# A change to a kernel

A Trainium2 kernel in raw Bass. Each change is traced through the code before it is run; then its result is given, and at the end why.

## The inputs

From the reference program:

~~~python
D_MODEL = 2048
BATCH = 1
SEQ = 256
DEPTH = 2
DEC_BATCH = 1
DEC_SEQ = 64
PAST_LEN = 512
CHUNK = 64
QBLOCK = 128
HEAD_DIM = 64
MIX_WIDTH = D_MODEL
GROUP_WIDTH = MIX_WIDTH // 4
A_HEADS = GROUP_WIDTH // HEAD_DIM
A_KV_HEADS = 2
A_WINDOW = 128
A_WIN_CHUNKS = A_WINDOW // CHUNK
B_HEADS = 4
B_QK_DIM = 64
B_V_DIM = GROUP_WIDTH // B_HEADS
C_HEADS = 8
C_Q_RANK = 384
C_KV_RANK = 128
C_NOPE = 64
C_ROPE = 32
C_V_DIM = GROUP_WIDTH // C_HEADS
ROPE_THETA = 10000.0
D_HEADS = 8
D_HEAD_DIM = GROUP_WIDTH // D_HEADS
D_FF = 4 * D_MODEL
PLE_DIM = 256
NORM_EPS = 1e-6
NEG = -1e30
IN_SPLITS = (A_HEADS * HEAD_DIM, A_KV_HEADS * HEAD_DIM, A_KV_HEADS * HEAD_DIM,
             B_HEADS * 2 * B_QK_DIM, B_HEADS * 2 * B_QK_DIM, B_HEADS * B_V_DIM,
             C_Q_RANK, C_KV_RANK, C_ROPE,
             D_HEADS * D_HEAD_DIM, D_HEADS * D_HEAD_DIM, D_HEADS * D_HEAD_DIM, D_HEADS)
IN_WIDTH = sum(IN_SPLITS)
kernel_name = 'hybrid_stream_encoder_step'
~~~

## The kernel

This version passes the check below. Parts that the changes do not touch are left out, as marked.

~~~python
import concourse.bass as bass
from concourse import mybir
from contextlib import ExitStack
DM, SEQ, DSEQ, PAST, DEPTH = 2048, 256, 64, 512, 2
TOK = SEQ + DSEQ
CHUNK, WINDOW = 64, 128
HD = 64
ROPE, CQR, CKVR = 32, 384, 128
FF, PLE = 8192, 256
EPS = 1e-6
NEG = -1e30
KB = DM // 128
UK = 2
RING = 4
FG = FF // DM
W_A, W_B, W_CL, W_CR, W_D, W_F = 0, 768, 2304, 2816, 2848, 4384
CEXT, DEXT = HD + ROPE, HD + 2
KEYS = PAST + DSEQ
ALLK = KEYS + SEQ
# ... lines 20 to 30 left out
MAPS = 4
def items_of(group):
    return [((0, 1), 0, 128), ((2, 3), 128, 128)] if group == "B" else [((m,), m * HD, HD) for m in range(MAPS)]
ITEMS = [(j, maps, col, w) for j, g in enumerate(GROUPS) for maps, col, w in items_of(g)]
N_ITEMS = len(ITEMS)
N_MAPS = MAPS * len(GROUPS)
def build(nc, I, O):
    f32 = mybir.dt.float32
    ALU, ACT, AX = mybir.AluOpType, mybir.ActivationFunctionType, mybir.AxisListType
# ... lines 40 to 52 stand in the diff
        gains = sb("gains", [128, 3, KB])
        ones = sb("ones", [128, 128])
        eps = sb("eps", [128, 1])
# ... lines 56 to 71 stand in the diff
        fcum = sb("fcum", [128, 7, 8])
        fsm = sb("fsm", [128, 8, 24])
        mx = sb("mx", [128, N_MAPS, 3])
        sums = sb("sums", [128, N_MAPS, 3])
        sm = sb("sm", [128, N_MAPS, 3])
# ... lines 77 to 92 stand in the diff
        ident = table[:, T_ID:T_ID + 128]
        tri = table[:, T_TRI:T_TRI + 128]
# ... lines 95 to 98 left out
            return vec[:, VOFF[name]:VOFF[name] + w]
        raw_loaded = [sem(f"raw_loaded{i}") for i in range(RING)]
# ... lines 101 to 109 stand in the diff
        inv_ready = sem("inv_ready")
        sig_in = sem("sig_in")
        sig_ready = sem("sig_ready")
# ... lines 113 to 140 left out
        hid_copied = sem("hid_copied")
# ... lines 142 to 147 left out
        pleT_copied = sem("pleT_copied")
# ... lines 149 to 151 left out
        x_loaded = sem("x_loaded")
        x_full = sem("x_full")
# ... lines 154 to 165 stand in the diff
        SLOPE_A = [2.0 ** -(h + 1) for h in range(8)]
        SLOPE_B = [2.0 ** -(2 * (h + 1)) for h in range(4)]
# ... lines 168 to 183 left out
        PREP_BASE, _t = {}, [0, 0]
# ... lines 185 to 226 left out
        def values(j, col, w, t):
            g, hh = GROUPS[j], j % 2
            if g == "C":
                return vtok[:, t, col:col + w]
            if t < 4:
                return vtok[:, t, 0:HD] if g == "A" else vtok[:, t, col:col + w]
            tile = {4: 2, 5: 0, 6: 1}[t]
            if g == "A":
                return proj[:, tile, 640 + hh * HD:640 + (hh + 1) * HD]
# ... lines 236 to 252 stand in the diff
            sp.dma_start(arena[0:DSEQ, 0:DM], I["x_sample"][0, :, :]).then_inc(x_loaded, 16)
            with sp.Fori(0, DEPTH) as l:
                w_in = I["w_in"]
                chunk(l, 0, w_in, 0, W_A, 512, 2)
                chunk(l, 2, w_in, 0, W_A + 512, 256, 4)
                for c in range(3):
                    chunk(l, 3 + 2 * c, w_in, 0, W_B + 512 * c, 512, 2)
                chunk(l, 9, w_in, 0, W_CL, 512, 2)
                load(l, 11, 0, 16 * 32, w_in[l, :, W_CR:W_D].rearrange("(a p) n -> p a n", p=128))
                load(l, 11, 1, 16 * 8, w_in[l, :, W_F:W_F + 8].rearrange("(a p) n -> p a n", p=128))
                for hh in range(2):
                    for half in range(2):
                        c0 = hh * 384 + half * 192
                        load(l, 11, 2 + 3 * hh + half, 576,
                             I["c_wq_up"][l, :, c0:c0 + 192].rearrange("(a p) n -> p a n", p=128))
# ... lines 268 to 284 stand in the diff
                             hid[:, :, :].rearrange("p a b -> p (a b)")[:, tile * DM:(tile + 1) * DM]).then_inc(x_loaded, 16)
            sp.wait_ge(y_copied, 12)
            sp.dma_start(O["y_sample"][0, :, :], arena[0:DSEQ, 0:DM]).then_inc(x_loaded, 16)
            sp.wait_ge(x_loaded, 96)
# ... lines 289 to 291 left out
        def _(pool):
            def hold(s, value):
                pool.wait_ge(s, value)
# ... lines 295 to 307 stand in the diff
                with nc.allow_non_contiguous_dma("feature-major gains"):
                    for i, name in enumerate(("g_mix", "g_mlp", "g_ple")):
                        pool.dma_start(gains[:, i, :], I[name][l, :].rearrange("(a p) -> p a", p=128)).then_inc(vec_loaded, 16)
                pool.dma_start(flog[:, 0:4, :], I["cache_d_logf"][l, 0, :, :].rearrange("(t p) h -> p t h", p=128))\
                    .then_inc(fc_loaded, 16)
                def loads(j):
# ... lines 314 to 316 left out
                    if g == "A":
                        pool.dma_start(kcache[:, 3, 0:HD], I["cache_a_k"][l, 0, :, hh, :]).then_inc(kc_loaded, 16)
                    elif g in "BD":
                        src = (I["cache_b_k"][l, 0].rearrange("(t p) h c d -> p t (h c d)", p=128) if g == "B"
                               else I["cache_d_k"][l, 0].rearrange("(t p) h d -> p t (h d)", p=128))
                        pool.dma_start(kcache[:, :, :], src[:, :, hh * 256:(hh + 1) * 256]).then_inc(kc_loaded, 16)
                    elif hh == 0:
                        pool.dma_start(kcache[:, :, 0:CKVR], I["cache_c_kv"][l, 0].rearrange("(t p) d -> p t d", p=128))\
                            .then_inc(kc_loaded, 16)
                        pool.dma_start(kcache[:, :, CKVR:CKVR + ROPE],
                                       I["cache_c_krope"][l, 0].rearrange("(t p) d -> p t d", p=128)).then_inc(kc_loaded, 16)
                    hold(job_out, l * 8 + j + 1)
                    if g == "A":
                        pool.dma_start(vtok[:, 3, 0:HD], I["cache_a_v"][l, 0, :, hh, :]).then_inc(vc_loaded, 16)
                    elif g in "BD":
                        src = (I["cache_b_v"][l, 0].rearrange("(t p) h d -> p t (h d)", p=128) if g == "B"
                               else I["cache_d_v"][l, 0].rearrange("(t p) h d -> p t (h d)", p=128))
                        pool.dma_start(vtok[:, 0:4, :], src[:, :, hh * 256:(hh + 1) * 256]).then_inc(vc_loaded, 16)
                def store(dst, src):
                    pool.dma_start(dst, src).then_inc(stored, 16)
# ... lines 337 to 341 left out
                def stored_group(n):
                    pool.wait_ge(stored, 16 * (l * N_STORED + STORED[n]))
                    pool.sem_inc(proj_free, 1)
# ... lines 345 to 372 left out
                loads(7)
                stored_group(3)
# ... lines 375 to 380 stand in the diff
        VC = [1, 2, 3, 4, 4, 4, 5, 6]
        @block.tensor
        def _(pe):
            mm = nc.tensor.matmul
            def hold(s, value):
                pe.wait_ge(s, value)
                pe.sem_inc(pe_passed, 1)
# ... lines 388 to 410 stand in the diff
            def w_in_chunk(l, c, no, first=False):
                n0, units, nk, ncol, _ = c
                half = no % 2
# ... lines 414 to 420 stand in the diff
                            wv = w[:, 0:16 * n].rearrange("p (a n) -> p a n", a=16)
                            for k in range(nk):
                                last = mm(ps[:, 4 * half + t, 32 * u:32 * u + n], xg[:, k * TOK + t * 128:k * TOK + t * 128 + 128],
                                          wv[:, k, :], start=(k == 0), stop=(k == nk - 1))
                        else:
                            wv = w[:, 0:nk * ncol].rearrange("p (a n) -> p a n", a=nk)
                            for k in range(nk):
                                kk = u * nk + k
# ... lines 429 to 432 left out
                    last.then_inc(unit_used, 1)
            def tr(out, in_):
                return nc.tensor.transpose(out, in_, ident[0:in_.shape[0], 0:in_.shape[0]])
            def prep(l, j):
                g = GROUPS[j] if j != "lat" else None
                for i, (what, m) in enumerate(PREP[j]):
# ... lines 439 to 442 left out
                    if what in ("q", "cq", "kn", "ckvn"):
                        src = {"q": lambda t: query_src(j, m, t), "kn": lambda t: new_key_src(j, m, t),
# ... lines 445 to 448 left out
                        tr(ps[0:w, b, o:o + 128], src(0)[:, :])
                        tr(ps[0:w, b, o + 128:o + 256], src(1)[:, :])
                        s = 0 if o else 256
                        tr(ps[0:w, b, s:s + DSEQ], src(2)[0:DSEQ, :]).then_inc(prep_full, 1)
                    else:
                        for t in range(3 if g == "A" else 0, 4):
                            src = kcache[:, t, 0:CKVR] if what == "ckvc" else cached_key_src(j, m, t)
                            last = tr(ps[0:src.shape[1], b, t * 128:(t + 1) * 128], src)
# ... lines 457 to 463 stand in the diff
                if hh:
                    hold(hid_copied, l * 16 + 2 * j)
                w = [unit(l, 11, 2 + 3 * hh + i)[:, 0:576].rearrange("p (a n) -> p a n", a=3) for i in range(2)]
                for t in range(3):
                    for i in range(2):
                        for k in range(3):
                            last = mm(ps[:, t, i * 192:(i + 1) * 192], cqT[:, k * TOK + t * 128:k * TOK + t * 128 + 128],
# ... lines 471 to 473 left out
                    else:
                        last.then_inc(unit_used, 2)
# ... lines 476 to 485 left out
                last.then_inc(unit_used, 1)
# ... lines 487 to 564 left out
            for k in range(KB):
# ... lines 566 to 569 left out
                tr(ps[:, k % 8, 256:TOK], arena[0:DSEQ, k * 128:(k + 1) * 128]).then_inc(x_full, 1)
            pe.sem_inc(unit_used, RING)
            with pe.Fori(0, DEPTH) as l:
                hold(half_free, l * CHUNKS + 2)
                for g in "ABCD":
# ... lines 575 to 591 left out
                    if g == "D":
# ... lines 593 to 595 left out
                        for tiles in ([0, 1, 2, 3, 4], [5, 6]):
                            for n, t in enumerate(tiles):
                                rows = DSEQ if t == 4 else 128
# ... lines 599 to 602 left out
                    for j in [jj for jj, gg in enumerate(GROUPS) if gg == g]:
                        if g == "C":
                            latents(l, j)
                        if j % 2 or g in "CD":
                            if g != "C":
                                hold(hid_copied, l * 16 + 2 * j)
# ... lines 609 to 613 left out
                        prep(l, j)
                        attention(l, j)
# ... lines 616 to 632 stand in the diff
                for fb in range(2):
                    for t, o, n in ((0, 0, 128), (1, 128, 128), (2, 256, DSEQ)):
                        last = tr(ps[:, 4 + fb, o:o + n], otmp[0:n, t, fb * 128:(fb + 1) * 128])
                last.then_inc(pleT_full, 1)
# ... lines 637 to 651 stand in the diff
                        rms_feature(l, 2, 1)
            hold(half_free, DEPTH * CHUNKS + 2)
# ... lines 654 to 672 left out
        def sq_views(name):
            out, at = [], 0
# ... lines 675 to 678 left out
        def prep_target(j, what, m, b):
# ... lines 680 to 686 left out
            if what == "q":
                return qT[0:K, m, :], ps[0:K, b, 0:TOK]
            if what == "kn":
                return kT[0:K, m, PAST:ALLK], ps[0:K, b, 0:TOK]
            k0 = PAST - cached_keys(GROUPS[j])
            return kT[0:K, m, k0:PAST], ps[0:K, b, k0:PAST]
        def scale_of(g):
            return CEXT ** -0.5 if g == "C" else HD ** -0.5
# ... lines 695 to 704 stand in the diff
            def norm(l, name):
                n = l * N_NORM + NORM[name] + 1
                for (src, t, h, w, _), dst in zip(norm_views(name), sq_views(name)):
                    last = A(dst, src, ACT.Square)
# ... lines 709 to 711 left out
                for _, t, h, w, o in norm_views(name):
                    lo, hi = spans.get(w, (o, o))
# ... lines 714 to 717 left out
            def prep(l, j):
                for i in range(0, len(PREP[j]), 2):
                    what, m = PREP[j][i]
                    act.wait_ge(prep_full, l * N_PREP + prep_no(j, i) + 1)
                    dst, src = prep_target(j, what, m, i % 8)
                    A(dst, src, ACT.Copy).then_inc(prep_copied[0], 1)
# ... lines 724 to 739 left out
            def attention(l, j):
# ... lines 741 to 743 left out
                for it in its:
# ... lines 745 to 749 left out
                    A(probT[:, 384:384 + nb * 64], ps[:, 5, 0:nb * 64], ACT.Copy)
                    A(probT[0:DSEQ, 384 + nb * 64:448 + nb * 64], ps[0:DSEQ, 5, nb * 64:nb * 64 + 64], ACT.Copy)\
# ... lines 752 to 755 left out
                for fb in range(2):
# ... lines 757 to 766 stand in the diff
                for j, g in enumerate(GROUPS):
# ... lines 768 to 772 left out
                    if j == 4:
# ... lines 774 to 776 left out
                        A(fsm[:, 2, :], fsm[:, 1, :], ACT.Exp, scale=-1.0).then_inc(fz_act, 1)
# ... lines 778 to 780 left out
                    if g == "C":
                        hh = j - 4
                        for i in range(0, 7, 2):
                            if i < 6:
                                act.wait_ge(lat_full, l * 16 + 8 * hh + 2 + i + 1)
                            else:
                                act.wait_ge(unit_used, l * UNITS + LAT0 + 3 * hh + 3 + RING)
                            b = 3 + i if i < 5 else i - 5
                            src = ps[:, b, :].rearrange("p (m d) -> p m d", m=MAPS)
                            A(kext[:, i, :, 0:HD], src[:, :, 0:HD], ACT.Copy)
                            A(vtok[:, i, :].rearrange("p (m d) -> p m d", m=MAPS), src[:, :, HD:128], ACT.Copy)\
# ... lines 792 to 795 left out
                    if j == 6:
                        act.wait_ge(proj_copied, l * N_WIN + 10)
# ... lines 798 to 819 stand in the diff
            STEPS = 1024
            count = [0]
# ... lines 822 to 828 stand in the diff
            def add(out, a, b):
                return V.tensor_tensor(out, a, b, ALU.add)
            def squares_pass(l, chunks):
# ... lines 832 to 837 stand in the diff
                    if i == 0:
                        dve.wait_ge(proj_free, l * 4 + "ABCD".index(g) + 1)
                    for t in range(3):
                        if t < 2:
                            dve.wait_ge(proj_full, l * 2 * N_WIN + 2 * no + t + 1)
                        else:
                            dve.wait_ge(unit_used, l * UNITS + n0 + units + RING)
# ... lines 845 to 874 left out
            def prep(l, j):
                for i in range(1, len(PREP[j]), 2):
                    what, m = PREP[j][i]
                    dve.wait_ge(prep_full, l * N_PREP + prep_no(j, i) + 1)
                    dst, src = prep_target(j, what, m, i % 8)
                    V.tensor_copy(dst, src).then_inc(prep_copied[1], 1)
            def bias_and_max(l, it):
                j, maps, _, _ = ITEMS[it]
                g, hh = GROUPS[j], j % 2
                for m in maps:
# ... lines 885 to 903 left out
                    if g == "A":
                        sink = v("a_sinks")[:, q:q + 1].broadcast_to([128, 3])
                        done(V.tensor_tensor(mx[:, q, :], mx[:, q, :], sink, ALU.max))
                        V.tensor_tensor(es[:, q, :], sink, mx[:, q, :], ALU.subtract).then_inc(sink_ready, 1)
                    V.tensor_scalar(sm[:, q, :], mx[:, q, :], -scale_of(g), None, ALU.mult).then_inc(shift_ready, 1)
            def attention(l, j):
# ... lines 910 to 912 left out
                for it in its:
# ... lines 914 to 917 left out
                    dve.wait_ge(probs_ready, l * N_MAPS + j * MAPS + maps[-1] + 1)
# ... lines 919 to 935 left out
                    V.tensor_copy(probT[:, 0:384], ps[:, 4, 0:384]).then_inc(probT_copied[1], 1)
# ... lines 937 to 954 left out
            def block_done(l, n0, no, m, units=8):
                if m < 3:
                    dve.wait_ge(bank_full, l * 3 * CHUNKS + 3 * no + m + 1)
                else:
                    dve.wait_ge(unit_used, l * UNITS + n0 + units + RING)
            def add_chunk(l, n0, no, half, blk):
# ... lines 961 to 965 left out
                last.then_inc(half_free, 1)
            V.memset(ps[:, :, :], 0.0).then_inc(x_copied, 1)
            dve.sem_inc(job_out, 1)
            dve.wait_ge(cleared, 1)
            for k in range(KB):
                dve.wait_ge(x_full, k + 1)
                last = V.tensor_copy(x[:, k, :], ps[:, k % 8, 0:TOK])
                if k < KB - 1:
                    last.then_inc(x_copied, 1)
# ... lines 975 to 981 stand in the diff
                dve.wait_ge(vec_loaded, 16 * N_VEC * (l + 1))
                V.tensor_scalar(v("a_sinks"), v("a_sinks"), HD ** 0.5, None, ALU.mult)
                V.tensor_scalar(v("b_gout"), v("b_gout"), vec[:, VOFF["lam_init"] + 1:VOFF["lam_init"] + 2], None, ALU.mult)
                mul(otmp[:, 0, 0:HD], v("b_lq1"), v("b_lk1"))
                done(mul(otmp[:, 0, HD:2 * HD], v("b_lq2"), v("b_lk2")))
# ... lines 987 to 991 left out
                for j, g in enumerate(GROUPS):
# ... lines 993 to 1000 left out
                    if j == 4:
# ... lines 1002 to 1017 left out
                        V.tensor_scalar(d, u, 1.0, 1e-30, ALU.subtract, ALU.add).then_inc(fz_ready, 1)
# ... lines 1019 to 1030 left out
                    if g == "C":
                        hh = j - 4
                        for t in range(3):
                            if t < 2:
                                dve.wait_ge(lat_full, l * 16 + 8 * hh + t + 1)
                            else:
                                dve.wait_ge(unit_used, l * UNITS + LAT0 + 3 * hh + 2 + RING)
                            V.tensor_copy(qext[:, t, :, :], ps[:, t, 0:MAPS * CEXT].rearrange("p (m d) -> p m d", m=MAPS))\
                                .then_inc(lat_copied[1], 1)
                        for i in (1, 3, 5):
                            dve.wait_ge(lat_full, l * 16 + 8 * hh + 2 + i + 1)
                            b = 3 + i if i < 5 else i - 5
                            src = ps[:, b, :].rearrange("p (m d) -> p m d", m=MAPS)
# ... lines 1044 to 1070 left out
                    if g == "D":
# ... lines 1072 to 1078 left out
                        nk = proj[:, :, 512 + hh * 256:768 + hh * 256].rearrange("p t (m d) -> p t m d", m=MAPS)
# ... lines 1080 to 1083 left out
                        V.tensor_scalar(K[:, :, :, HD], fcum[:, :, sel], -(HD ** 0.5), None, ALU.mult)
                        V.memset(K[:, :, :, HD + 1], 1.0)
                        V.memset(Q[:, :, :, HD], 1.0)
                        V.tensor_scalar(Q[:, 0:2, :, HD + 1], fcum[:, 5:7, sel], HD ** 0.5, None, ALU.mult)
                        V.tensor_scalar(Q[:, 2:3, :, HD + 1], fcum[:, 4:5, sel], HD ** 0.5, None, ALU.mult)\
                            .then_inc(ext_ready, 1)
# ... lines 1090 to 1121 stand in the diff
                def finish(b):
                    dve.wait_ge(sig_ready, l * 16 + b + 1)
                    done(mul(plout[:, b, :], t1[:, b % 2, :], plout[:, b, :]))
                    last = add(x[:, b, :], x[:, b, :], plout[:, b, :])
                    if b % 4 == 3:
# ... lines 1127 to 1135 stand in the diff
                dve.wait_ge(half_free, (l + 1) * CHUNKS + 2)
            hflat = hid[:, :, :].rearrange("p a b -> p (a b)")
            for i in range(12):
# ... lines 1139 to 1141 left out
                dst = hflat[:, t * DM + q * 512:t * DM + (q + 1) * 512] if t < 2 else arena[0:DSEQ, q * 512:(q + 1) * 512]
# ... lines 1143 to 1152 left out
def constants():
# ... lines 1154 to 1167 left out
    half = ROPE // 2
    inv = np.float32(10000.0) ** (-np.arange(half, dtype=np.float32) / np.float32(half))
    for tile, first in enumerate((0, 128, PAST)):
# ... lines 1171 to 1175 left out
def kernel(**inputs):
# ... lines 1177 to 1180 left out
    arrays, I, O = {}, {}, {}
    for name, a in {**inputs, **constants()}.items():
        a = np.ascontiguousarray(a)
        arrays[f"in_{name}"] = a
        I[name] = nc.dram_tensor(f"in_{name}", a.shape, mybir.dt.from_np(a.dtype), kind="ExternalInput").ap()
    for name, shape in OUTS:
        O[name] = nc.dram_tensor(f"out_{name}", shape, mybir.dt.float32, kind="ExternalOutput").ap()
# ... lines 1188 to 1190 left out
~~~

## The check

Each version is built for the chip and then run in the instruction-level simulator with its race detector on. The run must end, and the outputs must be finite and agree with the reference within bounds. A version can fail by a data race, a semaphore race, a deadlock, NaN or inf, wrong values, a read of memory that it has not written, or a refusal by the build. The simulator fills memory that was never written with NaN and refuses most reads of bytes that still belong to an earlier tile.

## Change 1, to the kernel above

~~~diff
--- before.py
+++ after.py
@@ -40,13 +40,25 @@
     X = AX.X
     ctx = ExitStack()
     with ctx:
-        def sb(name, shape):
-            return ctx.enter_context(nc.sbuf_tensor(name, shape, f32))
+        f32r = mybir.dt.float32r
+        top = [nc.sbuf_base + (-nc.sbuf_base) % 64]
+        def sb(name, shape, dtype=f32, at=None):
+            words = 1
+            for n in shape[1:]:
+                words *= n
+            if at is None:
+                at = top[0]
+                top[0] += 4 * (words + (-words) % 8)
+            return nc.alloc_sbuf_tensor_at(name, shape, dtype, offset=at)
         def sem(name):
             return ctx.enter_context(nc.semaphore(name))
         x = sb("x", [128, KB, TOK])
+        at = top[0]
         xg = sb("xg", [128, KB * TOK + 64])
+        xhi = sb("xhi", [128, KB, TOK], f32r, at)
+        at = top[0]
         hid = sb("hid", [128, KB, TOK])
+        hhi = sb("hhi", [128, KB, TOK], f32r, at)
         ring = sb("ring", [128, RING, 1024])
         table = sb("table", [128, T_END])
         vec = sb("vec", [128, VW])
@@ -56,16 +68,6 @@
         arena = sb("arena", [128, KB * TOK])
         proj = arena[:, 0:3 * 1544].rearrange("p (t n) -> p t n", t=3)
         plout = arena[:, :].rearrange("p (b n) -> p b n", b=KB)
-        cqT = sb("cqT", [128, 3 * TOK + 64])
-        ckvT = sb("ckvT", [128, ALLK])
-        kT = sb("kT", [128, MAPS, ALLK])
-        qT = sb("qT", [128, MAPS, TOK])
-        kext = sb("kext", [128, 7, MAPS, CEXT])
-        qext = sb("qext", [128, 3, MAPS, CEXT])
-        vtok = sb("vtok", [128, 7, 256])
-        kcache = sb("kcache", [128, 4, 256])
-        prob = sb("prob", [128, 4, 960])
-        probT = sb("probT", [128, 704])
         otok = sb("otok", [128, 3, 256])
         otmp = sb("otmp", [128, 3, 256])
         flog = sb("flog", [128, 7, 8])
@@ -77,16 +79,37 @@
         es = sb("es", [128, 8, 3])
         rinv = sb("rinv", [128, N_MAPS, 3])
         ssq = sb("ssq", [128, 64])
+        root = sb("root", [128, 64])
         rstd = sb("rstd", [128, 64])
         lam = sb("lam", [128, 8])
         rtok = sb("rtok", [128, 3])
         rroot = sb("rroot", [128, TOK])
-        root = sb("root", [128, 64])
         rfeat = sb("rfeat", [128, TOK])
         acc = sb("acc", [128, TOK + 64])
         t0 = sb("t0", [128, 2, TOK])
         t1 = sb("t1", [128, 2, TOK])
-        pleT = sb("pleT", [128, 2, TOK])
+        pleh = sb("pleh", [128, 2, TOK], f32r)
+        plel = sb("plel", [128, 2, TOK], f32r)
+        region = top[0]
+        cqT = sb("cqT", [128, 3 * TOK + 64])
+        ckvT = sb("ckvT", [128, ALLK])
+        kT = sb("kT", [128, MAPS, ALLK])
+        qT = sb("qT", [128, MAPS, TOK])
+        kext = sb("kext", [128, 7, MAPS, CEXT])
+        qext = sb("qext", [128, 3, MAPS, CEXT])
+        vtok = sb("vtok", [128, 7, 256])
+        kcache = sb("kcache", [128, 4, 256])
+        prob = sb("prob", [128, 4, 960])
+        probT = sb("probT", [128, 704])
+        end, top[0] = top[0], region
+        cqT_pad = cqT[:, 3 * TOK:]
+        whi = sb("whi", [128, RING, 1024], f32r)
+        wlo = sb("wlo", [128, RING, 1024], f32r)
+        at = top[0]
+        xlo = sb("xlo", [128, KB, TOK], f32r)
+        htmp = sb("htmp", [128, 2, 4, TOK], f32r, at)
+        hlo = sb("hlo", [128, KB, TOK], f32r)
+        assert max(end, top[0]) <= nc.sbuf_usable_end
         sq = prob[:, :, :].rearrange("p a b -> p (a b)")
         ps = ctx.enter_context(nc.psum_tensor("ps", [128, 8, 512], f32))
         psf = ps[:, :, :].rearrange("p b n -> p (b n)")
@@ -101,9 +124,11 @@
         unit_used = sem("unit_used")
         bank_full = sem("bank_full")
         half_free = sem("half_free")
-        relu_ready = sem("relu_ready")
         hid_ready = sem("hid_ready")
         gained = sem("gained")
+        split_ready = sem("split_ready")
+        hi_ready = sem("hi_ready")
+        lo_ready = sem("lo_ready")
         acc_ready = sem("acc_ready")
         rms_summed = sem("rms_summed")
         rms_ready = sem("rms_ready")
@@ -154,12 +179,14 @@
         x_copied = sem("x_copied")
         y_full = sem("y_full")
         y_copied = sem("y_copied")
+        pad_cleared = sem("pad_cleared")
         cleared = sem("cleared")
         pe_passed = sem("pe_passed")
         pool_passed = sem("pool_passed")
         step = sem("dve_step")
         block = ctx.enter_context(nc.Block())
         UNITS, TAIL0 = 400, 76
+        TAIL = UNITS - TAIL0
         SLOT = UNITS // RING
         CHUNKS = 44
         N_RMS = 2 + FG
@@ -236,17 +263,21 @@
             return proj[:, tile, 1024 + hh * 256 + col:1024 + hh * 256 + col + w]
         @block.sync
         def _(sp):
-            def load(l, q4, u, dst_cols, src):
+            def load(l, q4, u, dst_cols, src, tail=False):
                 s = u % RING
-                sp.wait_ge(unit_used, l * UNITS + 4 * q4 + u + 1)
+                if tail:
+                    sp.wait_ge(lo_ready, l * TAIL + 4 * q4 + u + 1 - TAIL0 - RING)
+                else:
+                    sp.wait_ge(unit_used, l * UNITS + 4 * q4 + u + 1)
                 dst = ring[:, s, 0:dst_cols]
                 if len(src.shape) == 3:
                     dst = dst.rearrange("p (a n) -> p a n", a=src.shape[1])
                 sp.dma_start(dst, src).then_inc(raw_loaded[s], 16)
-            def chunk(l, q4, w, rows, cols, ncol, kb):
+            def chunk(l, q4, w, rows, cols, ncol, kb, tail=False):
                 for u in range(KB // kb):
                     src = w[l, bass.ds(rows + u * kb * 128, kb * 128), bass.ds(cols, ncol)]
-                    load(l, q4, u, kb * ncol, src.rearrange("(a p) n -> p a n", p=128))
+                    load(l, q4, u, kb * ncol, src.rearrange("(a p) n -> p a n", p=128),
+                         tail and u >= RING if tail == "first" else tail)
             for tile in range(2):
                 sp.dma_start(hid[:, :, :].rearrange("p a b -> p (a b)")[:, tile * DM:(tile + 1) * DM],
                              I["x_prompt"][0, tile * 128:(tile + 1) * 128, :]).then_inc(x_loaded, 16)
@@ -268,17 +299,19 @@
                     load(l, 11, 4 + 3 * hh, 512, I["c_wkv_up"][l, :, hh * 512:(hh + 1) * 512])
                 for c in range(3):
                     chunk(l, 13 + 2 * c, w_in, 0, W_D + 512 * c, 512, 2)
-                with sp.Fori(0, 4) as c:
-                    chunk(l, 19 + 2 * c, I["w_out"], 0, 512 * c, 512, 2)
+                chunk(l, 19, I["w_out"], 0, 0, 512, 2, "first")
+                with sp.Fori(1, 4) as c:
+                    chunk(l, 19 + 2 * c, I["w_out"], 0, 512 * c, 512, 2, True)
                 with sp.Fori(0, FG) as g:
                     with sp.Fori(0, 4) as c:
-                        chunk(l, 27 + 16 * g + 2 * c, I["w_up"], 0, DM * g + 512 * c, 512, 2)
+                        chunk(l, 27 + 16 * g + 2 * c, I["w_up"], 0, DM * g + 512 * c, 512, 2, True)
                     with sp.Fori(0, 4) as c:
-                        chunk(l, 35 + 16 * g + 2 * c, I["w_down"], DM * g, 512 * c, 512, 2)
+                        chunk(l, 35 + 16 * g + 2 * c, I["w_down"], DM * g, 512 * c, 512, 2, True)
                 for c in range(4):
-                    load(l, 91, c, 1024, I["w_ple"][l, :, 512 * c:512 * (c + 1)].rearrange("(a p) n -> p a n", p=128))
+                    load(l, 91, c, 1024, I["w_ple"][l, :, 512 * c:512 * (c + 1)].rearrange("(a p) n -> p a n", p=128),
+                         True)
                 with sp.Fori(0, 4) as c:
-                    chunk(l, 92 + 2 * c, I["w_ple_gate"], 0, 512 * c, 512, 2)
+                    chunk(l, 92 + 2 * c, I["w_ple_gate"], 0, 512 * c, 512, 2, True)
             for tile in range(2):
                 sp.wait_ge(y_copied, 4 * (tile + 1))
                 sp.dma_start(O["y_prompt"][0, tile * 128:(tile + 1) * 128, :],
@@ -295,13 +328,14 @@
                 pool.sem_inc(pool_passed, 1)
             pool.dma_start(table[:, :], I["table"]).then_inc(table_loaded, 16)
             pool.sem_inc(proj_free, 1)
-            for t, val in ((ones[:, :], 1.0), (eps[:, :], EPS), (xg[:, KB * TOK:], 0.0), (cqT[:, 3 * TOK:], 0.0),
+            for t, val in ((ones[:, :], 1.0), (eps[:, :], EPS), (xg[:, KB * TOK:], 0.0),
                            (acc[:, TOK:], 0.0), (mx[:, :, :], 0.0), (flog[:, :, :], 0.0)):
                 nc.gpsimd.memset(t, val)
             nc.gpsimd.memset(sums[:, :, :], 1.0).then_inc(cleared, 1)
             with pool.Fori(0, DEPTH) as l:
                 hold(job_out, l * 8 + 1)
-                hold(gained, l * 48 + 1)
+                hold(half_free, l * CHUNKS + 2)
+                nc.gpsimd.memset(cqT_pad, 0.0).then_inc(pad_cleared, 1)
                 for name, w in VECS:
                     src = I[name][l, :] if name != "lam_init" else I["lam_init"][l, :]
                     pool.dma_start(vec[:, VOFF[name]:VOFF[name] + w], src.partition_broadcast(128)).then_inc(vec_loaded, 16)
@@ -375,6 +409,11 @@
                 hold(job_out, l * 8 + 9)
                 pool.dma_start(otmp[:, 0:2, :], I["p_prompt"][l, 0].rearrange("(t p) n -> p t n", p=128)).then_inc(ple_loaded, 16)
                 pool.dma_start(otmp[0:DSEQ, 2, :], I["p_sample"][l, 0]).then_inc(ple_loaded, 16)
+                with pool.Fori(0, TAIL // RING) as u4:
+                    for s in range(RING):
+                        hold(hi_ready, l * TAIL + RING * u4 + s + 1)
+                        nc.gpsimd.tensor_tensor(wlo[:, s, :], ring[:, s, :], whi[:, s, :].bitcast(f32), ALU.subtract)\
+                            .then_inc(lo_ready, 1)
             hold(stored, 16 * N_STORED * DEPTH)
         N_VEC = len(VECS) + 3
         KC = [1, 2, 3, 4, 6, 6, 7, 8]
@@ -388,23 +427,34 @@
             def unit(l, q4, u):
                 hold(raw_loaded[u % RING], 16 * (l * SLOT + q4 + u // RING + 1))
                 return ring[:, u % RING, :]
-            def gemm_chunk(l, q4, half, chunk_no, units, nk, src, before_unit=None, before_last=None):
+            def tail_unit(l, q4, u):
+                hold(lo_ready, l * TAIL + 4 * q4 + u + 1 - TAIL0)
+                return [w[:, u % RING, :].rearrange("p (a n) -> p a n", a=UK) for w in (whi, wlo)]
+            def product(out, w, k, m, x2, start, stop):
+                (hi, lo), (xh, xl), cols = w, x2, slice(m * 128, (m + 1) * 128)
+                mm(out, lo[:, k, cols], xh, start=start, stop=False)
+                mm(out, hi[:, k, cols], xl, start=False, stop=False)
+                return mm(out, hi[:, k, cols], xh, start=False, stop=stop)
+            def gemm_chunk(l, q4, half, chunk_no, src, before_unit=None, before_last=None):
+                units, nk = KB // UK, UK
                 hold(half_free, l * CHUNKS + chunk_no + 1)
                 for u in range(units):
-                    w = unit(l, q4, u).rearrange("p (a n) -> p a n", a=nk)
+                    w = tail_unit(l, q4, u)
                     if before_unit:
                         before_unit(u)
                     for m in range(4):
                         if m == 3 and u == 0 and before_last:
                             before_last()
                         for k in range(nk):
-                            last = mm(ps[:, 4 * half + m, 0:TOK], w[:, k, m * 128:(m + 1) * 128], src(u * nk + k),
-                                      start=(u == 0 and k == 0), stop=(u == units - 1 and k == nk - 1))
+                            last = product(ps[:, 4 * half + m, 0:TOK], w, k, m, src(u * nk + k),
+                                           u == 0 and k == 0, u == units - 1 and k == nk - 1)
                         if u == units - 1 and m < 3:
                             last.then_inc(bank_full, 1)
                     last.then_inc(unit_used, 1)
-            def xg_block(k):
-                return xg[:, k * TOK:(k + 1) * TOK]
+            def x_block(k):
+                return xhi[:, k, :], xlo[:, k, :]
+            def hid_block(k):
+                return hhi[:, k, :], hlo[:, k, :]
             def rms_feature(l, p, half):
                 hold(acc_ready, l * 3 + p + 1)
                 mm(ps[:, 4 * half + 3, 0:TOK], ones[:, :], acc[:, 0:TOK], start=True, stop=True).then_inc(rms_summed, 1)
@@ -414,7 +464,7 @@
                 for u in range(units):
                     w = unit(l, n0 // 4, (n0 % 4) + u)
                     if first:
-                        hold(gained, l * 48 + min(KB, (u + 1) * nk + 1) + 1)
+                        hold(gained, l * KB + min(KB, (u + 1) * nk + 1))
                     for t in range(3):
                         if ncol == 40:
                             n = (32, 8)[u]
@@ -457,7 +507,7 @@
                         last.then_inc(prep_full, 1)
             def latents(l, j):
                 hh = j - 4
-                n = PREP_BASE["lat"]
+                hold(pad_cleared, l + 1)
                 a, d = prep_waits(l, "lat", len(PREP["lat"]))
                 hold(prep_copied[0], a)
                 hold(prep_copied[1], d)
@@ -616,17 +666,18 @@
                 hold(hid_copied, (l + 1) * 16)
                 with pe.Fori(0, 2) as c2:
                     for h in range(2):
-                        gemm_chunk(l, 19 + 4 * c2 + 2 * h, h, c2 * 2 + h, 8, 2, lambda k: hid[:, k, :])
+                        gemm_chunk(l, 19 + 4 * c2 + 2 * h, h, c2 * 2 + h, hid_block,
+                                   before_unit=lambda u: hold(split_ready, l * 48 + 2 * u + 2))
                 with pe.Fori(0, FG) as g:
                     for c in range(4):
-                        gemm_chunk(l, 27 + 16 * g + 2 * c, c % 2, 4 + 8 * g + c, 8, 2, xg_block,
-                                   before_unit=(lambda u: hold(gained, l * 48 + 16 + 2 * u + 3)) if c == 0 else None,
+                        gemm_chunk(l, 27 + 16 * g + 2 * c, c % 2, 4 + 8 * g + c, x_block,
+                                   before_unit=(lambda u: hold(split_ready, l * 48 + 16 + 2 * u + 2)) if c == 0 else None,
                                    before_last=(lambda: hold(rms_ready, l * N_RMS + g + 2)) if c == 1 else None)
                         if c == 0:
                             hold(half_free, l * CHUNKS + 8 * g + 6)
                             rms_feature(l, 1, 1)
                     for c in range(4):
-                        gemm_chunk(l, 35 + 16 * g + 2 * c, c % 2, 8 + 8 * g + c, 8, 2, lambda k: hid[:, k, :],
+                        gemm_chunk(l, 35 + 16 * g + 2 * c, c % 2, 8 + 8 * g + c, hid_block,
                                    before_unit=(lambda u: hold(hid_ready, l * 64 + g * 16 + 2 * u + 2)) if c == 0 else None)
                 hold(ple_loaded, 32 * (l + 1))
                 hold(half_free, l * CHUNKS + 38)
@@ -637,15 +688,15 @@
                 hold(pleT_copied, l + 1)
                 for c in range(4):
                     hold(half_free, l * CHUNKS + 36 + c + 1)
-                    w = unit(l, 91, c).rearrange("p (a n) -> p a n", a=2)
+                    w = tail_unit(l, 91, c)
                     for m in range(4):
                         for k in range(2):
-                            last = mm(ps[:, 4 * (c % 2) + m, 0:TOK], w[:, k, m * 128:(m + 1) * 128], pleT[:, k, :],
-                                      start=(k == 0), stop=(k == 1))
+                            last = product(ps[:, 4 * (c % 2) + m, 0:TOK], w, k, m, (pleh[:, k, :], plel[:, k, :]),
+                                           k == 0, k == 1)
                         last.then_inc(bank_full if m < 3 else unit_used, 1)
                 for c in range(4):
-                    gemm_chunk(l, 92 + 2 * c, c % 2, 40 + c, 8, 2, xg_block,
-                               before_unit=(lambda u: hold(gained, l * 48 + 32 + 2 * u + 3)) if c == 0 else None,
+                    gemm_chunk(l, 92 + 2 * c, c % 2, 40 + c, x_block,
+                               before_unit=(lambda u: hold(split_ready, l * 48 + 32 + 2 * u + 2)) if c == 0 else None,
                                before_last=(lambda: hold(rms_ready, l * N_RMS + N_RMS)) if c == 1 else None)
                     if c == 0:
                         hold(half_free, l * CHUNKS + 42)
@@ -695,10 +746,19 @@
         @block.scalar
         def _(act):
             A = nc.scalar.activation
-            def gain_pass(l, p, done):
-                act.wait_ge(half_free, done)
+            def gain_pass(l):
+                act.wait_ge(half_free, l * CHUNKS + 2)
                 for b in range(KB):
-                    A(xg[:, b * TOK:(b + 1) * TOK], x[:, b, :], ACT.Copy, scale=gains[:, p, b:b + 1]).then_inc(gained, 1)
+                    A(xg[:, b * TOK:(b + 1) * TOK], x[:, b, :], ACT.Copy, scale=gains[:, 0, b:b + 1]).then_inc(gained, 1)
+            def upper_halves(l, n):
+                for s in range(RING):
+                    act.wait_ge(raw_loaded[s], 16 * (l * SLOT + n + 1))
+                    act.wait_ge(unit_used, l * UNITS + RING * n + s + 1)
+                    A(whi[:, s, :], ring[:, s, :], ACT.Copy).then_inc(hi_ready, 1)
+            def sigmoids(l, c):
+                for b in range(4 * c, 4 * c + 4):
+                    act.wait_ge(sig_in, l * 16 + b + 1)
+                    A(t1[:, b % 2, :], t0[:, b % 2, :], ACT.Sigmoid).then_inc(sig_ready, 1)
             def rms_root(l, n, src, dst):
                 act.wait_ge(rms_summed, l * N_RMS + n + 1)
                 A(dst, src, ACT.Sqrt, bias=eps[:, 0:1], scale=1.0 / DM).then_inc(rms_ready, 1)
@@ -757,10 +817,9 @@
                     act.wait_ge(oT_full, l * 16 + 2 * j + fb + 1)
                     A(hid[:, 2 * j + fb, :], ps[:, 7 - fb, 0:TOK], ACT.Copy).then_inc(hid_copied, 1)
             act.wait_ge(cleared, 1)
-            act.sem_inc(gained, 1)
             with act.Fori(0, DEPTH) as l:
                 act.wait_ge(vec_loaded, 16 * N_VEC * (l + 1))
-                gain_pass(l, 0, l * CHUNKS + 2)
+                gain_pass(l)
                 rms_root(l, 0, ps[:, 3, 0:3], rroot[:, 0:3])
                 act.wait_ge(proj_copied, l * N_WIN + 2)
                 norm(l, "A")
@@ -798,22 +857,22 @@
                         norm(l, "D")
                     prep(l, j)
                     attention(l, j)
-                gain_pass(l, 1, l * CHUNKS + 6)
+                with act.Fori(0, 8) as i:
+                    upper_halves(l, 19 + i)
                 with act.Fori(0, FG) as g:
-                    for c in range(4):
-                        for m in range(4):
-                            if c == 0 and m == 0:
-                                rms_root(l, 1 + g, ps[:, 7, 0:TOK], rroot[:, :])
-                            if m < 3:
-                                act.wait_ge(relu_ready, l * 48 + g * 12 + c * 3 + m + 1)
-                            else:
-                                act.wait_ge(half_free, l * CHUNKS + 2 + 4 + 8 * g + c + 1)
-                            A(hid[:, 4 * c + m, :], t0[:, m % 2, :], ACT.Square).then_inc(hid_ready, 1)
-                gain_pass(l, 2, l * CHUNKS + 38)
-                rms_root(l, 1 + FG, ps[:, 7, 0:TOK], rroot[:, :])
-                for b in range(KB):
-                    act.wait_ge(sig_in, l * 16 + b + 1)
-                    A(t1[:, b % 2, :], t0[:, b % 2, :], ACT.Sigmoid).then_inc(sig_ready, 1)
+                    with act.Fori(0, 3) as i:
+                        upper_halves(l, 27 + 16 * g + i)
+                    rms_root(l, 1 + g, ps[:, 7, 0:TOK], rroot[:, :])
+                    with act.Fori(3, 16) as i:
+                        upper_halves(l, 27 + 16 * g + i)
+                for i in range(9):
+                    upper_halves(l, 91 + i)
+                    if i and i % 2 == 1 and i > 2:
+                        c = (i - 3) // 2
+                        if c == 0:
+                            rms_root(l, 1 + FG, ps[:, 7, 0:TOK], rroot[:, :])
+                        sigmoids(l, c)
+                sigmoids(l, 3)
         @block.vector
         def _(dve):
             V = nc.vector
@@ -822,7 +881,7 @@
             def done(ins):
                 count[0] += 1
                 ins.then_inc(step, 1)
-                dve.wait_ge(step, here[0] * STEPS + count[0])
+                dve.wait_ge(step, here[0] + count[0])
             here = [None]
             def mul(out, a, b):
                 return V.tensor_tensor(out, a, b, ALU.mult)
@@ -832,6 +891,16 @@
                 dve.wait_ge(half_free, l * CHUNKS + 2 + chunks)
                 done(mul(hid[:, :, :], x[:, :, :], x[:, :, :]))
                 V.tensor_reduce(acc[:, 0:TOK], hid[:, :, :].rearrange("p b t -> p t b"), X, ALU.add).then_inc(acc_ready, 1)
+            def gain_split(l, p, chunks):
+                dve.wait_ge(half_free, l * CHUNKS + 2 + chunks)
+                for b in range(0, KB, 2):
+                    for i in range(2):
+                        last = V.tensor_scalar(xhi[:, b + i, :], x[:, b + i, :], gains[:, p, b + i:b + i + 1], None, ALU.mult)
+                    done(last)
+                    for i in range(2):
+                        V.scalar_tensor_tensor(out=xlo[:, b + i, :], in0=x[:, b + i, :], scalar=gains[:, p, b + i:b + i + 1],
+                                               in1=xhi[:, b + i, :].bitcast(f32), op0=ALU.mult, op1=ALU.subtract)\
+                            .then_inc(split_ready, 1)
             def w_in_chunks(l, g):
                 for i, (n0, units, nk, ncol, c0) in enumerate(WIN[g]):
                     no = WIN_NO[g] + i
@@ -975,7 +1044,7 @@
             last.then_inc(half_free, 2)
             dve.wait_ge(half_free, 2)
             with dve.Fori(0, DEPTH) as l:
-                here[0] = l
+                here[0] = l * STEPS
                 count[0] = 0
                 squares_pass(l, 0)
                 w_in_chunks(l, "A")
@@ -1090,32 +1159,53 @@
                     prep(l, j)
                     attention(l, j)
                 assert count[0] < STEPS - 40
+                dve.wait_ge(hid_copied, (l + 1) * 16)
+                for b in range(0, KB, 4):
+                    done(V.tensor_copy(htmp[:, b // 4 % 2, :, :], hid[:, b:b + 4, :]))
+                    done(V.tensor_tensor(hlo[:, b:b + 4, :], hid[:, b:b + 4, :], htmp[:, b // 4 % 2, :, :].bitcast(f32), ALU.subtract))
+                    V.tensor_copy(hhi[:, b:b + 4, :], htmp[:, b // 4 % 2, :, :].bitcast(f32)).then_inc(split_ready, 4)
                 with dve.Fori(0, 2) as c2:
                     for h in range(2):
                         add_chunk(l, TAIL0 + 16 * c2 + 8 * h, c2 * 2 + h, h, c2 * 8 + h * 4)
+                gain_split(l, 1, 4)
                 squares_pass(l, 4)
+                UP_STEPS = 2 * KB - 4
                 with dve.Fori(0, FG) as g:
+                    here[0] = l * STEPS + g * UP_STEPS
+                    at0 = count[0]
                     dve.wait_ge(rms_ready, l * N_RMS + g + 2)
                     V.reciprocal(rfeat[:, :], rroot[:, :]).then_inc(inv_ready, 1)
                     dve.wait_ge(inv_ready, l * (FG + 1) + g + 1)
                     for c in range(4):
                         for m in range(4):
                             block_done(l, TAIL0 + 32 + 64 * g + 8 * c, 4 + 8 * g + c, m)
-                            if c or m >= 2:
-                                dve.wait_ge(hid_ready, l * 64 + g * 16 + 4 * c + m - 1)
-                            last = V.scalar_tensor_tensor(out=t0[:, m % 2, :], in0=ps[:, 4 * (c % 2) + m, 0:TOK], scalar=0.0,
-                                                          in1=rfeat[:, :], op0=ALU.max, op1=ALU.mult)
-                            last.then_inc(relu_ready if m < 3 else half_free, 1)
+                            ins = V.scalar_tensor_tensor(out=t0[:, m % 2, :], in0=ps[:, 4 * (c % 2) + m, 0:TOK], scalar=0.0,
+                                                         in1=rfeat[:, :], op0=ALU.max, op1=ALU.mult)
+                            if m < 3:
+                                done(ins)
+                            else:
+                                ins.then_inc(half_free, 1)
+                                dve.wait_ge(half_free, l * CHUNKS + 2 + 4 + 8 * g + c + 1)
+                            mul(hhi[:, 4 * c + m, :], t0[:, m % 2, :], t0[:, m % 2, :])
+                            done(mul(t1[:, m % 2, :], t0[:, m % 2, :], t0[:, m % 2, :]))
+                            V.tensor_tensor(hlo[:, 4 * c + m, :], t1[:, m % 2, :], hhi[:, 4 * c + m, :].bitcast(f32),
+                                            ALU.subtract).then_inc(hid_ready, 1)
+                    assert count[0] - at0 == UP_STEPS
                     for c in range(4):
                         add_chunk(l, TAIL0 + 64 + 64 * g + 8 * c, 8 + 8 * g + c, c % 2, 4 * c)
-                squares_pass(l, 4 + 8 * FG)
+                here[0] = l * STEPS
+                count[0] += (FG - 1) * UP_STEPS
                 dve.wait_ge(pleT_full, l + 1)
-                V.tensor_copy(pleT[:, :, :], ps[:, 4:6, 0:TOK]).then_inc(pleT_copied, 1)
+                done(V.tensor_copy(pleh[:, :, :], ps[:, 4:6, 0:TOK]))
+                V.tensor_tensor(plel[:, :, :], ps[:, 4:6, 0:TOK], pleh[:, :, :].bitcast(f32), ALU.subtract)\
+                    .then_inc(pleT_copied, 1)
+                gain_split(l, 2, 4 + 8 * FG)
                 for c in range(4):
                     for m in range(4):
                         block_done(l, TAIL0 + 288 + c, 36 + c, m, 1)
                         last = V.tensor_copy(plout[:, 4 * c + m, :], ps[:, 4 * (c % 2) + m, 0:TOK])
                     last.then_inc(half_free, 1)
+                squares_pass(l, 4 + 8 * FG)
                 dve.wait_ge(rms_ready, l * N_RMS + N_RMS)
                 V.reciprocal(rfeat[:, :], rroot[:, :]).then_inc(inv_ready, 1)
                 dve.wait_ge(inv_ready, (l + 1) * (FG + 1))
@@ -1127,9 +1217,11 @@
                         last.then_inc(half_free, 1)
                 for b in range(KB):
                     c, m = b // 4, b % 4
+                    if b and m == 0:
+                        finish(b - 1)
                     block_done(l, TAIL0 + 292 + 8 * c, 40 + c, m)
                     mul(t0[:, b % 2, :], ps[:, 4 * (c % 2) + m, 0:TOK], rfeat[:, :]).then_inc(sig_in, 1)
-                    if b:
+                    if m:
                         finish(b - 1)
                 finish(KB - 1)
                 V.memset(lam[:, 7:8], 0.0).then_inc(step, STEPS - count[0])
~~~

### Trace

1. Hunks in order.
- Allocation becomes explicit: `xhi` shares `xg`, `hhi` shares `hid`, and `whi, wlo, xlo/htmp, hlo` share the attention region `cqT … probT`. `pleT` becomes `pleh, plel`.
- Semaphores: `relu_ready` goes; `split_ready, hi_ready, lo_ready, pad_cleared` come. `TAIL` = 324.
- SP: tail loads wait `lo_ready`.
- Pool: the `cqT` pad is cleared every layer, the `gained` hold becomes `half_free`, and a lower-half loop is added.
- PE: each tail product becomes three float32r matmuls. `gained` thresholds change, and `latents` waits `pad_cleared`.
- ACT: upper halves, with sigmoids interleaved.
- DVE: splits, squares of the relu, step offsets, and a moved `finish`.

2. Region bytes. Old: cqT 0–4096, ckvT –7424, kT –20736, qT –25856, kext –36608, qext –41216, vtok –48384, kcache –52480, prob –67840, probT –70656. New: whi 0–16384, wlo –32768, xlo –53248 (htmp 32768–43008), hlo –73728. The growth is 3072 here and 2560 for ple. Table and vec widths are left out, so the total cannot be formed; the large printed tensors plus the region come to roughly 197,000 bytes, and the final assert covers the rest.

3. Does the tail overwrite attention data still being read? ACT reaches `upper_halves(l, 19)` only after its `act.wait_ge(oT_full, l * 16 + 2 * j + fb + 1)` for j=7. That transpose follows every score and value matmul on PE, and the Trainium skill's TensorE page says matmuls complete in program order. So cqT, ckvT and kT are finished with. Pool's `wlo` follows `hi_ready`, hence the same point. DVE's htmp and hlo follow `dve.wait_ge(hid_copied, (l + 1) * 16)`, which comes from the same ACT copies. Closed.

4. Ring and slot rotation. Unit 76 (s=0) loads after `unit_used` ≥ 77; with RING=4 preset, unit 72 has been consumed. Unit 80 is a tail load: `lo_ready` ≥ 80+1-76-4 = 1, so Pool has finished unit 76. Pool waited `hi_ready`, so ACT has also read that slot. ACT's write of whi for unit 80 waits `unit_used` ≥ 81, meaning PE consumed unit 76, and PE itself waited for lo. Pool's wlo write inherits this through `hi_ready`. Last unit: 4*98+7 = 399; 81 groups of 4 = 324; ACT issues 8+64+9 = 81 groups. Layer 1's unit 0 waits `unit_used` 401, so unit 396 is consumed. `raw_loaded` at 16*(100l+n+1) matches one load per slot per group. Counts agree.

5. Can ACT stall PE in the up phase? For g, ACT prepares groups 0, 1, 2 and then does `rms_root`. Group 2 needs group 1's units consumed, which the end of chunk c=0 gives. PE then runs `rms_feature`, starts c=1 with group 2, and holds `rms_ready` at m=3 of u=0. ACT has no later group to finish first. Bank 7 is read by ACT before PE writes it again. No cycle.

6. Gate phase. ACT's i=3 (group 94) needs group 93 consumed, which ends chunk 0; then the root and `sigmoids(0)`. PE's chunk 1 resumes. Group 96 (i=5) needs chunk 1 complete, then `sigmoids(1)`. Group 97 needs PE in chunk 2, whose hold is `half_free` 43, meaning chunk 40 is freed.
That free comes from `finish(3)`, now done at b=4 before `block_done`; it needs only sig_ready 4, given by `sigmoids(0)`. At b=8 `finish(7)` frees chunk 41 for chunk 3, so group 99 can proceed. b=12 follows the same pattern, and `finish(15)` meets `sigmoids(3)`. t0 and t1 are reused only after `finish(b-2)`. No deadlock.

7. DVE splits. First trip b=0: htmp[0] copied, `done`; hlo subtracted, `done`; hhi copied over hid, `split_ready` +4. The htmp→hlo reads are fenced, and hid is overwritten only after hlo completed. PE's waits 2u+2 up to 16 are reached. `gain_split` adds 16 twice, total 48, matching the thresholds 16+2u+2 and 32+2u+2. xlo's RAW on xhi is fenced by `done(last)`; x's last update is fenced by the `half_free` wait. xhi over xg: w_in matmuls finished before the w_out chunks released their halves.

8. `squares_pass` writes hid, that is hhi, after 4 and after 36 chunks, when PE's reads are past. The next hhi write is later on DVE's own queue and behind waits. For g=1, hhi is rewritten after up data arrives, which PE produced after down g=0.

9. Relu: m<3 gives two `done`, m=3 gives one plus a `half_free` wait of 2+4+8g+c+1. Per chunk 7, per g 28 = `UP_STEPS`. Waits are l*1024+28g+count; after the loop count rises by 84 more, total 112. Could the final `STEPS - count[0]` go negative? The earlier assert keeps count below 984, and roughly 150 steps follow it, more than 40 of room. The attention count lies in omitted lines, so this stays a residual risk without a printed contradiction.

10. PLE: pleh is fenced before plel reads it; plel takes one PSUM input, as the Trainium skill's PSUM page demands. Banks 4 and 5 are rewritten by chunk 37 only after `pleT_copied`.

11. Layer change: the pad at 3072–4096 lies in whi slot 0. Pool clears it after `half_free` (l+1)*44+2, which DVE raises only when all gate matmuls are done. PE's `pad_cleared` ≥ l+1 precedes the latents. kcache and vtok loads sit behind the same hold; ACT's and DVE's early writes wait the same value. The `gained` threshold loses the preset 1 on both sides, and the xg pad still reaches PE through `cleared` and `gained`.

12. Operand rules: lower halves use ring and `whi` in SBUF on Pool; no PSUM. Splits start at partition 0. The Trainium skill does not say how Pool rounds a float32r output. hi*hi + hi*lo + lo*hi keeps most of fp32's accuracy. The removed `n = PREP_BASE["lat"]` might be used in omitted lines of `latents`; nothing printed uses it.

13. Weighing: no printed line yields a race, a cycle or a wrong count. The riskiest new access is the write of `whi` over kT, closed by ACT's last `oT_full` wait; next are the gate's interleaved sigmoids, closed by `if b and m == 0: finish(b - 1)`. Residual doubt sits in unseen step counts, float32r legality and space. The forecast is a pass.

Verdict before the run: it passes the check (chance of passing: 77 in 100).

### Result

The version passed the check.

## Why change 1 passed

A near version read memory that it had not written, or went out of bounds:

~~~text
RuntimeError: Attempt to read data for sbuf tensor cqT_83 (id: 40) accessed memory that's potentially conflicting with
  - whi_93 (line 52, 
~~~

From that version to this one:

~~~diff
--- before.py
+++ after.py
@@ -180,4 +180,5 @@
         y_full = sem("y_full")
         y_copied = sem("y_copied")
+        pad_cleared = sem("pad_cleared")
         cleared = sem("cleared")
         pe_passed = sem("pe_passed")
@@ -328,5 +329,5 @@
             pool.dma_start(table[:, :], I["table"]).then_inc(table_loaded, 16)
             pool.sem_inc(proj_free, 1)
-            for t, val in ((ones[:, :], 1.0), (eps[:, :], EPS), (xg[:, KB * TOK:], 0.0), (cqT_pad, 0.0),
+            for t, val in ((ones[:, :], 1.0), (eps[:, :], EPS), (xg[:, KB * TOK:], 0.0),
                            (acc[:, TOK:], 0.0), (mx[:, :, :], 0.0), (flog[:, :, :], 0.0)):
                 nc.gpsimd.memset(t, val)
@@ -335,4 +336,5 @@
                 hold(job_out, l * 8 + 1)
                 hold(half_free, l * CHUNKS + 2)
+                nc.gpsimd.memset(cqT_pad, 0.0).then_inc(pad_cleared, 1)
                 for name, w in VECS:
                     src = I[name][l, :] if name != "lam_init" else I["lam_init"][l, :]
@@ -506,5 +508,5 @@
             def latents(l, j):
                 hh = j - 4
-                n = PREP_BASE["lat"]
+                hold(pad_cleared, l + 1)
                 a, d = prep_waits(l, "lat", len(PREP["lat"]))
                 hold(prep_copied[0], a)
~~~

The place where it breaks most easily is the zero pad of `cqT`. `cqT_pad` is bytes 3840 to 4096 of the shared region, and `whi` slot 0 is bytes 0 to 4096. Each layer's tail therefore overwrites the pad. `latents` reads it back: at t=2, k=2 its slice is columns 896 to 1024 of `cqT`, and the pad starts at 960.

The near version cleared `cqT_pad` once, in the list before Pool's layer loop. After layer 0's tail those bytes belong to `whi`. The message reports just that, a read of `cqT_83` on bytes conflicting with `whi_93`. It names no reading instruction; likely it is this matmul in layer 1.

Here the memset runs every layer, after `hold(half_free, l * CHUNKS + 2)`, when the previous layer's gate products are finished, and raises `pad_cleared`. PE's `hold(pad_cleared, l + 1)` in `latents` orders the read after it. The rule, that most reads of bytes last written under another tensor are refused, comes from the message and the stated check. Before the change `cqT` had its own bytes, so one clear was enough. What the near version would do on a chip is not run.

The trace in hindsight. The forecast was right. Step 11 decided it: the pad's bytes inside `whi` slot 0, the per-layer clear behind `half_free`, and the `pad_cleared` wait. Step 13 ranked the write over `kT` and the sigmoids as riskier; the near run failed at the pad.

One figure is false: step 11 puts the pad at 3072–4096, but it starts at column 960, so at 4 bytes a column it is bytes 3840 to 4096. It still lies in `whi` slot 0, so the step's conclusion holds. Recounted and right: 324 tail units in 81 groups, 28 `done` steps per g, `half_free` 43 for gate chunk 2, region ends 70656 and 73728.

Step 3 rests on the left-out PE attention lines and step 9 on left-out step counts. The pass settles for the simulator the doubts about space, the `STEPS - count[0]` remainder, the removed `n`, and float32r operands and accuracy. How a chip's Pool rounds float32r stays open.

To carry over. When buffers become overlays reused in every loop trip, check each constant that was written once before the loop, padding included: where the overlay writes over its bytes, it must be given its own bytes or be rewritten in each trip, after the overlay's last reader and ordered before its own next read.
